# A change to a kernel

A Trainium2 kernel in raw Bass. Each change is traced through the code before it is run; then its result is given, and at the end why.

## The inputs

From the reference program:

~~~python
D_MODEL = 1024
BATCH = 1
SEQ = 128
DEPTH = 2
DEC_BATCH = 1
DEC_SEQ = 512
PAST_LEN = 128
GRID_W = 64
N_ATT_LAYERS = (DEPTH + 1) // 2
N_SSD_LAYERS = DEPTH // 2
EPS = 1e-6
MIX_W = D_MODEL
DA_HEADS = 4
DA_HD = 64
DA_QK_W = DA_HEADS * 2 * DA_HD
DA_V_W = DA_HEADS * 2 * DA_HD
POOL_W = MIX_W - DA_V_W
POOL_WINDOWS = (2, 4, 8, 16)
POOL_GROUPS = 4
POOL_GC = POOL_W // POOL_GROUPS
ATT_IN_W = 2 * DA_QK_W + DA_V_W + POOL_W
Q_BLOCK = 128
ROPE_THETA = 10000.0
ROPE_NF = DA_HD // 4
SSD_DI = 2 * D_MODEL
SSD_HEADDIM = 64
SSD_HEADS = SSD_DI // SSD_HEADDIM
SSD_GROUPS = 4
SSD_STATE = 128
SSD_CONV = 3
SSD_CHUNK = 128
SSD_XBC_W = SSD_DI + 2 * SSD_GROUPS * SSD_STATE
SSD_IN_W = SSD_DI + SSD_XBC_W + 2 * SSD_HEADS
D_FF = 2816
FFN_CONV = 3
kernel_name = "hybrid_diffusion_diffattn_pool_ssd_step"
~~~

The reference program's inputs, by name, type and shape:

~~~text
x_prompt: float32 [1, 128, 1024]
x_sample: float32 [1, 512, 1024]
cache_k: float32 [1, 1, 128, 4, 2, 64]
cache_v: float32 [1, 1, 128, 4, 128]
state_ssm_fwd: float32 [1, 1, 32, 64, 128]
state_ssm_bwd: float32 [1, 1, 32, 64, 128]
c: float32 [1, 1024]
c_ctx: float32 [1024]
ada_w: float32 [2, 1024, 6144]
ada_b: float32 [2, 6144]
norm_mix_g: float32 [2, 1024]
norm_ffn_g: float32 [2, 1024]
att_w_in: float32 [1, 1024, 2048]
att_lambda: float32 [1, 4, 64]
att_subln_g: float32 [1, 128]
pool_w: float32 [1, 4, 128, 128]
pool_scale: float32 [1, 512]
att_w_out: float32 [1, 1024, 1024]
ssd_w_in: float32 [1, 1024, 5184]
ssd_conv_w: float32 [1, 3, 3072]
ssd_conv_b: float32 [1, 3072]
ssd_dt_bias: float32 [1, 2, 32]
ssd_a_log: float32 [1, 2, 32]
ssd_d: float32 [1, 32]
ssd_norm_g: float32 [1, 2048]
ssd_w_out: float32 [1, 2048, 1024]
ffn_w_up: float32 [2, 1024, 5632]
ffn_conv_w: float32 [2, 3, 5632]
ffn_conv_b: float32 [2, 5632]
ffn_w_down: float32 [2, 2816, 1024]
final_norm_g: float32 [1024]
~~~

## The kernel

This version passes the check below. Parts that the changes do not touch are left out, as marked.

~~~python
import math
from contextlib import ExitStack
import numpy as np
import concourse.bass as bass
from concourse import mybir
F32 = mybir.dt.float32
F32R = mybir.dt.float32r
ALU = mybir.AluOpType
ACT = mybir.ActivationFunctionType
AXX = mybir.AxisListType.X
P = 128
D = 1024
KD = D // P
NP_, NS = 128, 512
W = NP_ + 2 + NS
# ... lines 16 to 19 left out
CHUNKS = 1 + NS // P
HEADS = 4
HD = 64
# ... lines 23 to 29 left out
EPS = 1e-6
LAM_INIT = 0.8 - 0.6 * math.exp(0.0)
# ... lines 32 to 45 left out
def chunk_col(c):
    return 0 if c == 0 else S0 + (c - 1) * P
PARAM_ROWS = (("c_ctx", 8), ("c", 8), ("norm_mix_g", 16), ("norm_ffn_g", 16), ("pool_scale", 4), ("att_subln_g", 1),
              ("ada_b", 96), ("ssd_norm_g", 16), ("ssd_conv_w", 72), ("ssd_conv_b", 24), ("ffn_conv_w", 264),
              ("ffn_conv_b", 88))
PARAM_AT = {}
# ... lines 52 to 55 left out
N_PARAM = _n
PARAM_TILES = -(-N_PARAM // P)
N_PAR_DMA = sum((PARAM_AT[n_] + r_ - 1) // P - PARAM_AT[n_] // P + 1 for n_, r_ in PARAM_ROWS)
N_PAR_DMA_0 = sum(PARAM_AT[n_] < P for n_, r_ in PARAM_ROWS)
def att_schedule():
    after = {}
# ... lines 62 to 64 left out
        def at(i, *ev):
            put(3 * h + 3 + i // 4, i % 4, *ev)
# ... lines 67 to 86 left out
    after[(15, 3)] = after.get((15, 3), []) + [("pwin", 3, 0), ("pout", 3), ("out", 0), ("out", 1)] + \
# ... lines 88 to 118 left out
    after = {}
# ... lines 120 to 171 left out
class Steps:
    def __init__(self, eng, sem):
        self.eng, self.sem, self.n, self.off = eng, sem, 0, 0
# ... lines 175 to 177 left out
    def wait(self):
        self.eng.wait_ge(self.sem, self.off + self.n)
# ... lines 180 to 187 left out
def build(nc, A, O):
    with ExitStack() as ctx:
        base = -(-nc.sbuf_base // 32) * 32
        top = [base]
        def at(name, shape, dt, offset):
            t = nc.alloc_sbuf_tensor_at(name, shape, dt, offset=offset)
            return t, offset + -(-4 * int(np.prod(shape[1:])) // 32) * 32
# ... lines 195 to 208 left out
        ident, m_le, m_ge, perm = (consts[:, i * P:(i + 1) * P] for i in range(4))
# ... lines 210 to 212 left out
        wdt_hi = fixed("wdt_hi", [P, KD, 64], F32R)
        wdt_lo = fixed("wdt_lo", [P, KD, 64], F32R)
        dtb_bc = fixed("dtb_bc", [P, 64])
        a_bc = fixed("a_bc", [P, 64])
        early_end = top[0]
        ones = fixed("ones", [P, P])
        par = fixed("par", [P, N_PARAM])
        mod = fixed("mod", [P, 96, 2])
        gain1 = fixed("gain1", [P, 4, KD, 2])
        small = fixed("small", [P, 64])
        d_bc = fixed("d_bc", [P, 32])
        h_at = top[0]
        h_hi = fixed("h_hi", [P, KD, W], F32R)
        h_lo = fixed("h_lo", [P, KD, W], F32R)
# ... lines 227 to 233 left out
        ada0 = [at(f"ada0_{i}", [P, 2, D], F32, g_at + i * 2 * D * 4)[0] for i in range(5)]
        ada_att = [at(f"ada_att{i}", [P, 2, D], F32, g_at + (2 * i + 1) * 4 * W * 4)[0] for i in range(2)]
# ... lines 236 to 240 left out
        ada1 = [fixed("ada1_0", [P, 2, D])] + \
            [at(f"ada1_{i}", [P, 2, D], F32, END - (4 - i) * ada_size)[0] for i in range(1, 4)]
# ... lines 243 to 245 left out
        sums0, _end = at("sums0", [P, W], F32, _end)
# ... lines 247 to 250 left out
        xT = fixed("xT", [P, KD, W])
        rest_at = top[0]
# ... lines 253 to 259 stand in the diff
        sv_ffn = tn[0][:, 0:KD * 32].rearrange("p (k c) -> p k c", c=32)
        ada_row = [a(f"ada_row{i}", [P, 2 * P]) for i in range(2)]
# ... lines 262 to 264 left out
        a = phase(rest_at, sv_at)
# ... lines 266 to 270 left out
        x_in = a("x_in", [P, CHUNKS, D])
        par_in = a("par_in", [P, PARAM_TILES, P])
        wdt = a("wdt", [P, KD, 64])
        lam_in = a("lam_in", [P, 4, HD])
        svec = a("svec", [P, KD, 2])
        a = phase(rest_at)
        a("_pad2", [P, 2 * W])
        a("_pad3", [P, CHUNKS, P])
        fg_bc = a("fg_bc", [P, D])
        y_out = [a(f"y_out{i}", [P, D]) for i in range(2)]
# ... lines 281 to 356 left out
        def h_at_k(n, k):
# ... lines 358 to 360 left out
            return h_hi[:, k, :], h_lo[:, k, :]
        scr_x = nc.dram_tensor("scr_x", (P, KD, W), F32, kind="Internal").ap()
# ... lines 363 to 377 left out
        def x_bank(c):
            return 4 if c % 2 == 0 else 2
        def bank(b, n=512, o=0):
            return ps[:, 512 * b + o:512 * b + o + n]
        def sem(name):
            return ctx.enter_context(nc.semaphore(name))
# ... lines 384 to 386 left out
        ada_att_in = [sem(f"ada_att_in{i}") for i in range(2)]
        ada1_in = [sem(f"ada1_in{i}") for i in range(4)]
# ... lines 389 to 395 stand in the diff
        k_stored, v_stored, acs_stored, st_in_dma, st_stored, fg_in = (sem(n) for n in (
            "k_stored", "v_stored", "acs_stored", "st_in_dma", "st_stored", "fg_in"))
# ... lines 398 to 402 left out
        dve_step = sem("dve_step")
        act_step = sem("act_step")
        par_ps = sem("par_ps")
        par_done = sem("par_done")
        svec_done = sem("svec_done")
        memset_done = sem("memset_done")
        xt_ps = sem("xt_ps")
        xt_done = sem("xt_done")
        wdt_hi_done = sem("wdt_hi_done")
        lam_e = sem("lam_e")
        abc_done = sem("abc_done")
        lam_s = sem("lam_s")
# ... lines 415 to 419 left out
        sq_added = sem("sq_added")
        y_added = sem("y_added")
        sq_ready = sem("sq_ready")
        ss_done = sem("ss_done")
        ms_done = sem("ms_done")
# ... lines 425 to 428 left out
        gain_done = sem("gain_done")
# ... lines 430 to 433 left out
        h_hi_done = sem("h_hi_done")
        h_ready = sem("h_ready")
# ... lines 436 to 490 left out
        def pcol(name, i=0):
            return par[:, PARAM_AT[name] + i:PARAM_AT[name] + i + 1]
# ... lines 493 to 495 left out
        def h_done(n, k):
            return h_ready, 8 * n + k + 1
# ... lines 498 to 522 left out
        def att_col(t):
            return (t % 3) * 512 + (t // 3) * P if t < 12 else 1536 + pool_group(t - 12) * P
# ... lines 525 to 532 left out
        w_att = A["att_w_in"][0].rearrange(kp, p=P)
# ... lines 534 to 551 left out
        def _(sp):
            def param_rows(first):
# ... lines 554 to 567 left out
                for name, rows in PARAM_ROWS:
                    r = 0
                    while r < rows:
                        i, p0 = divmod(PARAM_AT[name] + r, P)
                        m = min(rows - r, P - p0)
                        if (i == 0) == first:
                            sp.dma_start(par_in[p0:p0 + m, i, :], srcs[name][r:r + m, :]
                                         ).then_inc(par_dma if first else par_dma2, 16)
# ... lines 576 to 578 left out
            def ada(s):
                l, j = divmod(ADA_J[s // 4], 6)
                src = w_ada[l][:, 2 * (s % 4):2 * (s % 4) + 2, j * D:(j + 1) * D]
                if s < 8:
                    if s >= 5:
                        sp.wait_ge(ada_mm, s - 4)
                    sp.dma_start(ada0[s % 5][:, :, :], src).then_inc(ada0_in[s % 5], 16)
                elif s < 16:
                    if s < 10:
                        sp.wait_ge(ada_mm, 8)
                    else:
                        sp.wait_ge(att_mm, ATT_USE[("ada", (s - 10) // 2)] + 1)
                    sp.dma_start(ada_att[s % 2][:, :, :], src).then_inc(ada_att_in[s % 2], 16)
                else:
                    if s > 19:
                        sp.wait_ge(ada_mm, ada_done(s - 4))
                    if s == 19:
                        sp.wait_ge(sv_moved, 1)
                    sp.dma_start(ada1[s % 4][:, :, :], src).then_inc(ada1_in[s % 4], 16)
            def load(slot, t, src, k=KD):
                if not (isinstance(t, int) and t < 4):
                    sp.wait_ge(w_split, t - 3)
# ... lines 601 to 613 stand in the diff
            sp.dma_start(a_bc[:, :], A["ssd_a_log"][0].rearrange("a b -> (a b)").partition_broadcast(P)
# ... lines 615 to 624 stand in the diff
            sp.wait_ge(x_spilled, 16)
            sp.dma_start(rope[:, :, :], A["tables"][:, 4 * P:4 * P + 2 * NS].rearrange("p (a b) -> p a b", a=2)
                         ).then_inc(rope_in, 16)
# ... lines 628 to 630 left out
            load(0, 4, w_att[:, :, att_col(4):att_col(4) + P])
            ada(8)
            ada(9)
            sp.wait_ge(rb_done, 1)
            sp.dma_start(ck_in[:, :, :], A["cache_k"][0, 0].rearrange("t h c d -> t h (c d)")).then_inc(ck_dma, 16)
            for t in range(5, 16):
                load(t % 4, t, w_att[:, :, att_col(t):att_col(t) + P])
                for i, at_ in enumerate((6, 7, 9)):
                    if t == at_:
                        ada(10 + 2 * i)
                        ada(11 + 2 * i)
# ... lines 642 to 653 left out
            for t in range(16, 20):
                load(t % 4, t, w_ao[:, :, (t - 16) * P:(t - 15) * P])
# ... lines 656 to 739 left out
            for e in range(40):
                load(e % 4, T_E + e, w_ssd[:, :, ssd_col(e):ssd_col(e) + P])
                if e == 3:
                    sp.wait_ge(acc_free_dve, dve_accs(A_E - 1))
                    sp.dma_start(scr_x, xT[:, :, :]).then_inc(x_spilled, 16)
# ... lines 745 to 762 left out
            sp.dma_start(xT[:, :, :], scr_x).then_inc(x_back, 16)
# ... lines 764 to 810 left out
        def _(pe):
            mm, tr = nc.tensor.matmul, nc.tensor.transpose
# ... lines 813 to 836 left out
            def h_wait(n):
                def ready(k):
# ... lines 839 to 842 left out
                    pe.wait_ge(*h_done(n, k))
                return ready
            def ada_steps(steps, b=None):
                for s in steps:
                    raw_, sv = ada_bufs(s)
                    pe.wait_ge(*ada_landed(s))
                    if s == 0:
                        pe.wait_ge(svec_done, 2)
                    elif s % 4 == 0 and b is None:
                        pe.wait_ge(mod_done, s // 4)
                    if s == 16:
                        pe.wait_ge(sv_moved, 1)
                    for k in range(2):
                        for q in range(4):
                            ins = mm(bank(6 if b is None else b, 2 * P)[32 * q:32 * q + 32, :], sv[:, 2 * (s % 4) + k, :],
                                     raw_[:, k, 2 * P * q:2 * P * (q + 1)],
                                     start=k == 0 and (s % 4 == 0 if b is None else s % 2 == 0),
                                     stop=k == 1 and (s % 4 == 3 if b is None else s % 2 == 1))
                    if b is None:
                        ins.then_inc(ada_mm, 1)
                return ins
            def ada_turn(m, b=6):
                pe.wait_ge(ada_rows, m + 1)
                for j in range(2):
                    ins = tr(bank(b, P, j * P), ada_row_of(m)[:, j * P:(j + 1) * P], ident)
                return ins
# ... lines 869 to 878 stand in the diff
                ins.then_inc(ss_done, 1)
            def rb(src, pair=4):
                mm(bank(pair, P), ones[:, :], src[:, 0, :], start=True, stop=True)
                return mm(bank(pair + 1), ones[:, :], src[:, 1:CHUNKS, :], start=True, stop=True)
            def norm_rb(n):
# ... lines 884 to 891 stand in the diff
                    pe.wait_ge(xt_done, c - 1)
                b = x_bank(c)
# ... lines 894 to 908 stand in the diff
            for i in range(1, PARAM_TILES):
# ... lines 910 to 917 stand in the diff
                return ATT_BANK[key]
            def out_first(ks):
# ... lines 920 to 930 left out
            for ev in ATT:
                kind = ev[0]
                if kind == "mm":
                    _, t, q = ev
                    if q == 0:
                        begin(t, t)
# ... lines 937 to 943 stand in the diff
                        else:
                            pe.wait_ge(half_free, t)
                    if (t, q) == (0, 3):
# ... lines 947 to 954 stand in the diff
                    if q == 1:
                        ins.then_inc(half_done, 1)
# ... lines 957 to 964 left out
                if kind == "S":
# ... lines 966 to 971 left out
                    for half in range(2 if j else 1):
                        k0, n = (P + half * (KEYS // 2), KEYS // 2) if j else (0, P)
                        for c in range(2):
                            rows = slice(HD * c, HD * c + HD)
# ... lines 976 to 982 left out
                if kind == "ada":
                    ada_steps((8 + 2 * ev[1], 9 + 2 * ev[1]), b).then_inc(att_mm, 1)
# ... lines 985 to 1279 left out
            ss(4)
            for c in range(CHUNKS):
# ... lines 1282 to 1284 left out
                for k in range(KD):
                    ins = tr(bank(b + k // 4, P, (k % 4) * P), xT[:, k, chunk_col(c):chunk_col(c) + P], ident)
                ins.then_inc(fin_ps, 1)
        @block.scalar
        def _(act):
            A_ = nc.scalar.activation
            step = Steps(act, act_step)
            SCALE = HD ** -0.5
# ... lines 1293 to 1298 stand in the diff
            ins.then_inc(svec_done, 1)
# ... lines 1300 to 1315 stand in the diff
                A_(small[:, 8:13], small[:, 0:5], ACT.Sqrt).then_inc(root_done, 1)
            def high(n, k):
                act.wait_ge(gain_done, n + 1)
                hi, _ = h_at_k(n, k)
                for s_, cols in SEGS:
                    ins = A_(hi[:, cols], xT[:, k, cols], ACT.Copy, scale=gain1[:, n, k, s_:s_ + 1])
                ins.then_inc(h_hi_done, 1)
            def shift_high(n, after):
                act.wait_ge(mod_done, after)
# ... lines 1325 to 1339 stand in the diff
            for ev in ATT:
                kind = ev[0]
                if kind == "mm":
                    _, t, q = ev
                    if q == 3 and t < 12:
                        h, i = divmod(t, 3)
                        act.wait_ge(*acc_free(t))
                        buf = (q_raw, k_raw, v_raw)[i]
# ... lines 1348 to 1353 stand in the diff
                    b = att_wait(ev)
                    if h:
                        act.wait_ge(k_stored, 16 * h)
                    A_(kT[h % 2][:, NP_ + NS:], bank(b, P, P), ACT.Copy)
                    A_(k_out[:, :], bank(b, P), ACT.Copy).then_inc(att_free_act, 1)
                elif kind == "trv":
# ... lines 1360 to 1363 left out
                    A_(v_tok[h % 2][:, 0:CHUNKS, :], bank(b, CHUNKS * P, 3 * P), ACT.Copy).then_inc(att_free_act, 1)
                elif kind == "S":
                    _, h, j = ev
                    n = 5 * h + j
                    for c in range(2):
# ... lines 1369 to 1374 left out
                        A_(prob[j % 2][:, c, 0:P if j == 0 else KEYS], src, ACT.Exp, bias=small[:, i:i + 1],
                           scale=SCALE, accum_out=small[:, i + 4:i + 5]).then_inc(att_free_act, 1)
                elif kind == "T":
# ... lines 1378 to 1380 left out
                    A_(attT[j % 2][:, 0:n, :], bank(b, n * P, 3 * P), ACT.Copy).then_inc(att_free_act, 1)
                elif kind == "PV":
# ... lines 1383 to 1387 left out
                    A_(o_sb[:, col:col + P], bank(b, P), ACT.Copy).then_inc(att_free_act, 1)
                    if j == 4:
                        act.wait_ge(*att_end(ev))
                        A_(o_sq[:, 0:NP_], o_sb[:, 0:NP_], ACT.Square)
                        A_(o_sq[:, S0:S0 + NS], o_sb[:, S0:S0 + NS], ACT.Square).then_inc(o_sqd, 1)
# ... lines 1393 to 1395 left out
                elif kind == "rbO":
                    h = ev[1]
                    act.wait_ge(*att_end(ev))
                    A_(g_hi[:, h, :], o_nrm[:, :], ACT.Copy).then_inc(o_hi, 1)
                elif kind == "pool":
                    g = ev[1]
                    act.wait_ge(*att_end(ev))
                    act.wait_ge(att_mm, ATT_USE[("ada", 3)] + 1)
                    A_(g_hi[:, 4 + pool_group(g), :], pmul[:, :], ACT.Copy).then_inc(pool_hi, 1)
            def square(n, m, free, buf, before=False):
# ... lines 1406 to 1408 left out
                if isinstance(m, int) and m == 0:
                    act.wait_ge(ss_done, n)
                    buf = sums(n)
                else:
                    act.wait_ge(sq_added, 7 * (n - 1) if isinstance(m, int) and m < 2 else m + (7 * n - 9))
                A_(buf, xT_at(m), ACT.Square).then_inc(sq_ready, 1)
# ... lines 1415 to 1419 left out
            act.wait_ge(att_mm, ATT_USE[("ada", 3)] + 1)
            A_(sv_ffn[:, :, :], sv_in[:, :, :], ACT.Copy).then_inc(sv_moved, 1)
# ... lines 1422 to 1432 left out
            def ffn(l, t0, a0):
                wc = PARAM_AT["ffn_conv_w"] + l * 132
                n_ = 2 * l + 1
                for p, (m0, n) in enumerate(PARTS):
                    tp, ap = t0 + 2 * m0 + 8 * p, a0 + 2 * m0 + 8 * p
                    f0 = FT * l + m0
                    def pair(i):
                        for half, buf in enumerate((cg, cv)):
# ... lines 1441 to 1449 left out
                            for s_, cols in ((0, slice(0, S0)), (1, slice(S0, W))):
                                b_ = 24 + 2 * half + s_
                                ins = A_(buf[:, cols], acc(half)[:, cols], ACT.Identity, bias=small[:, b_:b_ + 1],
                                         scale=param_at(m + (wc + 44)))
# ... lines 1454 to 1458 left out
                        A_(dst, hm[:, :], ACT.Copy).then_inc(ffn_hi, 1)
# ... lines 1460 to 1472 left out
            for k in range(KD):
# ... lines 1474 to 1476 left out
                ins.then_inc(h_hi_done, 1)
            act.wait_ge(dtT_mm, 1)
            A_(dt_T[:, :], bank(6, W, 512 - HALF)[0:64, :], ACT.Copy).then_inc(dtT_copied, 1)
            act.wait_ge(x_spilled, 32)
# ... lines 1481 to 1485 left out
            def y_high(k):
# ... lines 1487 to 1489 left out
                A_(y_hi[:, k, :], yg[:, k, :], ACT.Copy, scale=pcol("ssd_norm_g", k)).then_inc(yn_hi, 1)
                if k >= 3:
                    act.wait_ge(y_added, k - 2)
                A_(y_squares(k), yg[:, k, :], ACT.Square).then_inc(y_sqd, 1)
# ... lines 1494 to 1496 left out
            for ev in SSD:
                kind = ev[0]
                if kind == "mm":
# ... lines 1500 to 1517 left out
                    A_(buf[:, :], acc(e % 2), ACT.Identity, bias=conv_row("ssd_conv_b", m),
                       scale=conv_row("ssd_conv_w", 24 + m)).then_inc(conv_id, 1)
# ... lines 1520 to 1525 left out
                elif kind == "dtT":
                    act.wait_ge(dt_xb, 1)
                    step(A_(dt_e, dt_x, ACT.Abs))
                    step.wait()
                    A_(dt_e, dt_e, ACT.Exp, scale=-1.0).then_inc(dt_exp, 1)
                elif kind == "acsT":
# ... lines 1532 to 1534 left out
                    A_(wst[:, :, :], wst[:, :, :], ACT.Exp).then_inc(acs_exp, 1)
# ... lines 1536 to 1550 left out
                elif kind == "init":
# ... lines 1552 to 1555 left out
                    A_(st_f[1][:, :] if d_ == 0 else st_b[:, 3, :], bank(b), ACT.Copy).then_inc(ssd_free_act, 1)
                elif kind == "seg":
                    n = 5 * g + ev[2]
                    c = ev[2]
                    for d_ in range(2):
# ... lines 1561 to 1566 left out
                        step.wait()
                        A_(R_[:, d_, :, :], R_[:, d_, :, :], ACT.Exp, scale=-1.0).then_inc(seg_exp, 1)
                elif kind == "stT":
                    for d_ in range(2):
# ... lines 1571 to 1573 left out
                        A_(st_out[:, :, :], bank(b).rearrange("p (q n) -> p q n", q=4), ACT.Copy
# ... lines 1575 to 1581 left out
            for hi, i, _, _, k0, k1 in H2_PADS:
                ins = A_(hi[:, i:i + k1 - k0, PADS], mod[:, 72 + k0:72 + k1, :], ACT.Copy)
            ins.then_inc(shift_hi, 1)
            for m in range(KD):
                square(3, m, (so_x, m + 1), sq[m % 2][:, :], before=m < 7)
                if m == 7:
                    A_(h_hi[:, 7, PADS], mod[:, 79, :], ACT.Copy).then_inc(shift_hi, 1)
            root(3)
            ffn(1, T_F1, A_F1)
            act.wait_ge(ms_done, 5)
            A_(small[:, 8:13], small[:, 0:5], ACT.Sqrt).then_inc(root_done, 1)
        @block.vector
        def _(dve):
            tt, ts, stt, cp = nc.vector.tensor_tensor, nc.vector.tensor_scalar, nc.vector.scalar_tensor_tensor, \
                nc.vector.tensor_copy
            step = Steps(dve, dve_step)
            RANGES = ((0, slice(0, NP_)), (1, slice(S0, S0 + NS)))
            f32 = lambda ap: ap.bitcast(F32)
# ... lines 1600 to 1611 stand in the diff
            def mod_out(m, b):
                i = 8 * ADA_J[m]
                dst = mod[:, i:i + 8, :].rearrange("p (q j) s -> p q j s", j=2)
                src = bank(b, 2 * P).rearrange("p (j q x) -> p q j x", j=2, q=4)[:, :, :, 0:2]
                bias = par[:, PARAM_AT["ada_b"] + i:PARAM_AT["ada_b"] + i + 8].rearrange("p (q j) -> p q j", j=2)
                return tt(dst, src, bc(bias, 3, 2), ALU.add)
# ... lines 1618 to 1620 left out
            def gain(n, after):
                ks = slice(0, KD)
# ... lines 1623 to 1625 left out
                g0, c0 = PARAM_AT[name] + 8 * l, l * 48 + j * 8
                stt(gain1[:, n, ks, :], mod[:, c0 + ks.start:c0 + ks.stop, :], 1.0,
# ... lines 1628 to 1634 stand in the diff
            def add_square(n, m, buf):
                dve.wait_ge(sq_ready, m + (8 * n - 7))
                if not (isinstance(m, int) and m == 1):
                    dve.wait_ge(sq_added, m + (7 * n - 8))
                tt(sums(n), sums(n), buf[:, :], ALU.add).then_inc(sq_added, 1)
            def low(n, k):
                dve.wait_ge(gain_done, n + 1)
                dve.wait_ge(h_hi_done, 8 * n + k + 1)
                hi, lo = h_at_k(n, k)
                for s_, cols in RANGES:
                    ins = stt(lo[:, cols], xT[:, k, cols], gain1[:, n, k, s_:s_ + 1], f32(hi[:, cols]), ALU.mult,
                              ALU.subtract)
                    (step(ins) if s_ == 0 else ins.then_inc(h_ready, 1))
            def shift_low(n):
# ... lines 1649 to 1651 left out
                tt(h_lo[:, :, PADS], mod[:, i:i + 8, :], f32(h_hi[:, :, PADS]), ALU.subtract).then_inc(shift_lo, 1)
            def root_row(n):
                inv_root(n)
                tt(diag[:, :, :], bc(ident, 1, CHUNKS), bc(small[:, 48:53], 2, P), ALU.mult).then_inc(diag_done, 1)
            def row(n):
# ... lines 1657 to 1659 left out
                for s_, cols in RANGES:
                    step(cp(rrow(n)[:, cols], bank(4, P) if s_ == 0 else bank(5)))
                step.wait()
            def scale(slot, n):
                step(tt(acc(slot), acc(slot), rrow(n)[:, :], ALU.mult))
                step.wait()
            def side_pads(slot):
                step(cp(acc_wide(slot)[:, 0:W + 2:W + 1], acc(slot)[:, PADS]))
            root_row(0)
# ... lines 1669 to 1699 stand in the diff
                for t_ in (pooled[0], o_nrm):
                    step(nc.vector.memset(t_[:, PADS], 0.0))
                step.wait()
# ... lines 1703 to 1707 left out
            def pool_in(p_, half):
                t, buf = 12 + p_, pb_in[p_ % 2]
                src = att_acc(t, half)
                if half == 0:
# ... lines 1712 to 1718 left out
                    step.wait()
# ... lines 1720 to 1726 left out
            for ev in ATT:
                kind = ev[0]
                if kind == "mm":
# ... lines 1730 to 1740 left out
                    if t == 0:
                        if q == 1:
                            continue
                        dve.wait_ge(x_spilled, 16)
                    for half in ((0, 1) if t == 0 else (q // 2,)):
                        cols = HALVES[half]
                        if half == 0 and t:
                            dve.wait_ge(half_done, t + 1)
                        else:
# ... lines 1750 to 1756 stand in the diff
                    d_ = ev[2]
                    r, nlo = (1 << d_) >> 1, window_at(d_)
                    nhi = 672 - (0 if d_ == 0 else nlo - 1)
                    s_ = pb[1 + (d_ - 1) % 2] if d_ else pb_in[ev[1] % 2]
                    if d_ == 0:
                        dve.wait_ge(half_free, 13 + ev[1])
                        dve.wait_ge(acc_free_dve, dve_accs(12 + ev[1]))
                        step.wait()
                    a0_, b0_ = (-1, 0) if d_ == 0 else (-r, r)
                    step(tt(pb[1 + d_ % 2][:, nlo:nhi], s_[:, nlo + a0_:nhi + a0_], s_[:, nlo + b0_:nhi + b0_], ALU.add))
                    step.wait()
                    continue
                if kind == "pout":
                    p_ = ev[1]
                    s_ = pb[1 + pool_group(p_) % 2]
# ... lines 1772 to 1775 left out
                    step(tt(out[:, 0:NP_], s_[:, 8:8 + NP_], inv_n[:, 0:NP_], ALU.mult))
                    step(tt(out[:, S0:S0 + NS], s_[:, 152:152 + NS], inv_n[:, NP_:], ALU.mult))
                    step.wait()
                    step(tt(out[:, 0:NP_], out[:, 0:NP_], pb_in[p_ % 2][:, 8:8 + NP_], ALU.subtract))
                    tt(out[:, S0:S0 + NS], out[:, S0:S0 + NS], pb_in[p_ % 2][:, 152:152 + NS], ALU.subtract
# ... lines 1781 to 1783 left out
                if kind == "ada":
                    b = att_wait(ev)
                    m, part = divmod(ev[1] + 4, 2)
                    if part == 0:
                        cp(ada_row_of(m)[:, :], bank(b, 2 * P)).then_inc(att_free_dve, 1)
                    else:
                        dve.wait_ge(*att_end(("ada", ev[1] - 1)))
                        tt(ada_row_of(m)[:, :], ada_row_of(m)[:, :], bank(b, 2 * P), ALU.add).then_inc(att_free_dve, 1)
# ... lines 1792 to 1800 left out
                if kind in ("rotq", "rotk"):
# ... lines 1802 to 1807 left out
                    step.wait()
                    tt(rtmp, bank(b), rope[:, 1, :], ALU.mult).then_inc(att_free_dve, 1)
                    step(tt(sam, sam, rope[:, 0, :], ALU.mult))
                    if kind == "rotq":
                        step(cp(qr[h % 2][:, 0:P], src[:, 0:P]))
                        step.wait()
                        step(tt(qr[h % 2][:, P:], sam, rtmp, ALU.add))
                        step.wait()
                        nc.vector.memset(small[:, 62:63], 0.0).then_inc(q_roped, 1)
                    else:
                        step(cp(kT[h % 2][:, 0:P], src[:, 0:P]))
                        step.wait()
                        step(tt(kT[h % 2][:, P:P + NS], sam, rtmp, ALU.add))
                        step.wait()
                        nc.vector.memset(small[:, 61:62], 0.0).then_inc(k_roped, 1)
                elif kind == "S":
                    _, h, j = ev
                    for c in range(2):
# ... lines 1826 to 1829 left out
                        step.wait()
                        ts(small[:, i:i + 1], small[:, 54 + c:55 + c], -HD ** -0.5, None, ALU.mult
                           ).then_inc(smax, 1)
                elif kind == "mix":
# ... lines 1834 to 1838 left out
                    step.wait()
# ... lines 1840 to 1843 left out
                    step.wait()
                    stt(att[j % 2][:, 0:n], prob[j % 2][:, 1, 0:n], small[:, 58:59], att[j % 2][:, 0:n], ALU.mult,
                        ALU.add).then_inc(att_a, 1)
                    dve.wait_ge(att_a, 5 * h + j + 1)
                    t_before[j % 2] = ATT_USE[("T", h, j)]
                elif kind == "ssO":
                    h = ev[1]
                    b = att_wait(ev)
                    ts(small[:, 32:37], bank(b, 5), 1.0 / P, EPS, ALU.mult, ALU.add).then_inc(att_free_dve, 1)
                    dve.wait_ge(o_root, h + 1)
                    step(nc.vector.reciprocal(small[:, 45:50], small[:, 40:45]))
                    step.wait()
# ... lines 1856 to 1859 left out
                elif kind == "rbO":
# ... lines 1861 to 1864 left out
                    for s_, cols in RANGES:
                        rbp = bank(b, P) if s_ == 0 else bank(b + 1)
                        ins = stt(o_nrm[:, cols], o_sb[:, cols], small[:, 22:23], rbp, ALU.mult, ALU.mult)
                        (step(ins) if s_ == 0 else ins.then_inc(att_free_dve, 1))
                    dve.wait_ge(o_hi, h + 1)
                    tt(g_lo[:, h, :], o_nrm[:, :], f32(g_hi[:, h, :]), ALU.subtract).then_inc(g_ready, 1)
                elif kind == "pool":
# ... lines 1872 to 1878 left out
                    tt(g_lo[:, 4 + pool_group(g), :], pmul[:, :], f32(g_hi[:, 4 + pool_group(g), :]), ALU.subtract).then_inc(g_ready, 1)
            def col(t_, m):
                return t_[:, m, :] if isinstance(m, int) else t_[:, bass.ds(m, 1), :]
            def residual(l, j, m, slot):
                for s_, cols in RANGES:
# ... lines 1884 to 1889 left out
                    (step(ins) if s_ == 0 else ins.then_inc(acc_free_dve, 1))
# ... lines 1891 to 1908 left out
            def ffn(l, t0, a0):
# ... lines 1910 to 1914 left out
                step.wait()
                step(tt(nws[:, :], nws[:, :], par[:, wc + 88:wc + 132], ALU.subtract))
                root_row(n_)
                for p, (m0, n) in enumerate(PARTS):
# ... lines 1919 to 1924 left out
                    def pair(i):
                        for half, buf in enumerate((cg, cv)):
# ... lines 1927 to 1933 left out
                            ts(small[:, 24 + 2 * half:26 + 2 * half], acc(half)[:, PADS], nw, pcol_at(m + bc_), ALU.mult,
                               ALU.add).then_inc(ffn_v, 1)
# ... lines 1936 to 1938 left out
                            step.wait()
                            stt(buf[:, :], src[:, 2:W + 2], pcol_at(m + (wc + 88)), buf[:, :], ALU.mult,
                                ALU.add).then_inc(acc_free_dve, 1)
# ... lines 1942 to 1949 left out
                        tt(col(g_lo, i), hm[:, :], f32(col(g_hi, i)), ALU.subtract).then_inc(f_ready, 1)
# ... lines 1951 to 1983 left out
            dve.wait_ge(gain_done, 3)
            def low_2(k):
                dve.wait_ge(h_hi_done, 16 + k + 1)
                for s_, cols in RANGES:
                    ins = stt(h_lo[:, k, cols], tn[k % 2][:, cols], modc(1, 0, k, s_), f32(h_hi[:, k, cols]),
                              ALU.add, ALU.subtract)
                    (step(ins) if s_ == 0 else ins.then_inc(h_ready, 1))
            for k in range(KD):
                if k >= 2:
                    dve.wait_ge(*h_done(2, k - 2))
                for s_, cols in RANGES:
                    rbp = bank(4, P) if s_ == 0 else bank(5)
                    ins = stt(tn[k % 2][:, cols], xT[:, k, cols], gain1[:, 2, k, s_:s_ + 1], rbp, ALU.mult, ALU.mult)
                    (step(ins) if s_ == 0 else ins.then_inc(t_done, 1))
# ... lines 1998 to 2002 left out
            dve.wait_ge(x_spilled, 32)
            c64 = lambda ap: ap.rearrange("p (c x) -> p c x", c=CHUNKS)
            def chain(ins):
                step(ins)
                step.wait()
# ... lines 2008 to 2011 left out
            def time_steps(e):
# ... lines 2013 to 2021 left out
                elif e == 2:
# ... lines 2023 to 2025 left out
                    tt(da3, dt[:, :, :], bc(a_bc[:, :], 1, CHUNKS), ALU.mult).then_inc(da_done, 1)
# ... lines 2027 to 2032 left out
            def y_low(k):
# ... lines 2034 to 2037 left out
                if k:
                    if k > 1:
                        dve.wait_ge(y_added, k - 1)
                    tt(y_sums[:, :], y_sums[:, :], y_squares(k), ALU.add).then_inc(y_added, 1)
# ... lines 2042 to 2056 left out
            for ev in SSD:
# ... lines 2058 to 2077 left out
                if kind == "dtT":
                    b = ssd_wait(ev)
                    tt(c64(dt_x), c64(bank(b, 320)), bc(dtb_bc[:, :], 1, CHUNKS), ALU.add).then_inc(ssd_free_dve, 1)
# ... lines 2081 to 2084 left out
                if kind == "sum":
                    b = ssd_wait(ev + (0,))
                    cp(acs[:, :, :], c64(bank(b, 320))).then_inc(ssd_free_dve, 1)
                    b = ssd_wait(ev + (1,))
                    cp(dec[:, :, :], c64(bank(b, 320))).then_inc(ssd_free_dve, 1)
# ... lines 2090 to 2241 left out
        for at, n in ((0, NP_), (NP_, NS)):
# ... lines 2243 to 2245 left out
def kernel(**inputs):
# ... lines 2247 to 2251 left out
    for name, a in [(n, inputs[n]) for n in _INS] + [("tables", table), ("inv_n", inv_n)]:
        a = np.ascontiguousarray(a)
        arrays[f"in_{name}"] = a
        A[name] = nc.dram_tensor(f"in_{name}", a.shape, mybir.dt.from_np(a.dtype), kind="ExternalInput").ap()
# ... lines 2256 to 2260 left out
~~~

## The check

Each version is built for the chip and then run in the instruction-level simulator with its race detector on. The run must end, and the outputs must be finite and agree with the reference within bounds. A version can fail by a data race, a semaphore race, a deadlock, NaN or inf, wrong values, a read of memory that it has not written, or a refusal by the build. The simulator fills memory that was never written with NaN and refuses most reads of bytes that still belong to an earlier tile.

## Change 1, to the kernel above

~~~diff
--- before.py
+++ after.py
@@ -253,7 +253,7 @@
         a = phase(rest_at)
         sq = [a(f"sq{i}", [P, W]) for i in range(2)]
         diag = a("diag", [P, CHUNKS, P])
-        x_sqs = at("x_sqs", [P, KD, P], F32, rest_at)[0]
+        x_sqs = at("x_sqs", [P, D], F32, rest_at)[0]
         tn = [a(f"tn{i}", [P, W]) for i in range(2)]
         cg, cv, sg, hm = (a(n, [P, W]) for n in ("cg", "cv", "sg", "hm"))
         rbs = a("rbs", [P, W])
@@ -389,7 +389,7 @@
         consts_in, par_dma, x_dma, bcast_in, wdt_in, ones_done = (sem(n) for n in
                                                        ("consts_in", "par_dma", "x_dma", "bcast_in", "wdt_in", "ones_done"))
         x_chunk = [sem(f"x_chunk{c}") for c in range(CHUNKS)]
-        par_dma2, x_sqd, x_summed = sem("par_dma2"), sem("x_sqd"), sem("x_summed")
+        par_dma2, hs_hi_done, hs_ready = sem("par_dma2"), sem("hs_hi_done"), sem("hs_ready")
         x_spilled, x_back, rope_in, ck_dma, cv_dma0, cv_dma1 = (sem(n) for n in (
             "x_spilled", "x_back", "rope_in", "ck_dma", "cv_dma0", "cv_dma1"))
         inv_in = sem("inv_in")
@@ -601,13 +601,17 @@
                 sp.dma_start(raw[slot][:, 0:k, :], src).then_inc(raw_in[slot], 16)
             sp.dma_start(consts[:, :], A["tables"][:, 0:4 * P]).then_inc(consts_in, 16)
             assert param_rows(True) == N_PAR_DMA_0
-            for s in range(4):
+            for s in range(3):
                 ada(s)
-            for t in range(2):
-                load(t, t, w_att[:, :, att_col(t):att_col(t) + P])
+            load(0, 0, w_att[:, :, att_col(0):att_col(0) + P])
+            ada(3)
             assert param_rows(False) == N_PAR_DMA - N_PAR_DMA_0
             for s in range(4, 8):
                 ada(s)
+            load(1, 1, w_att[:, :, att_col(1):att_col(1) + P])
+            sp.wait_ge(xt_done, CHUNKS)
+            sp.dma_start(scr_x, xT[:, :, :]).then_inc(x_spilled, 16)
+            load(2, 2, w_att[:, :, att_col(2):att_col(2) + P])
             sp.dma_start(lam_in[:, :, :], A["att_lambda"][0].partition_broadcast(P)).then_inc(bcast_in, 16)
             sp.dma_start(dtb_bc[:, :], A["ssd_dt_bias"][0].rearrange("a b -> (a b)").partition_broadcast(P)
                          ).then_inc(bcast_in, 16)
@@ -615,10 +619,7 @@
                          ).then_inc(bcast_in, 16)
             sp.dma_start(d_bc[:, :], A["ssd_d"][0].partition_broadcast(P)).then_inc(bcast_in, 16)
             sp.dma_start(wdt[:, :, :], w_ssd[:, :, DI + 3072:DI + 3072 + 64]).then_inc(wdt_in, 16)
-            sp.wait_ge(xt_done, CHUNKS)
-            sp.dma_start(scr_x, xT[:, :, :]).then_inc(x_spilled, 16)
-            for t in range(2, 4):
-                load(t, t, w_att[:, :, att_col(t):att_col(t) + P])
+            load(3, 3, w_att[:, :, att_col(3):att_col(3) + P])
             sp.dma_start(pmat[:, :, :], A["pool_w"][0].rearrange("g c d -> c g d")).then_inc(pmat_in, 16)
             sp.wait_ge(*h_done(0, KD - 1))
             sp.wait_ge(mod_done, 2)
@@ -869,10 +870,7 @@
             def burst(m):
                 ada_steps(range(4 * m, 4 * m + 4))
             def ss(n):
-                if n == 0:
-                    pe.wait_ge(x_summed, CHUNKS)
-                else:
-                    pe.wait_ge(sq_added, 7 * n)
+                pe.wait_ge(sq_added, 7 * n)
                 for c in range(CHUNKS):
                     ins = mm(bank(7, 1, c), sums(n)[:, chunk_col(c):chunk_col(c) + P], ones[:, 0:1], start=True,
                              stop=True)
@@ -884,8 +882,6 @@
                 pe.wait_ge(diag_done, n + 1)
                 rb(diag).then_inc(rb_done, 1)
             pe.wait_ge(consts_in, 16)
-            pe.wait_ge(par_dma, 16 * N_PAR_DMA_0)
-            tr(bank(0, P), par_in[:, 0, :], ident).then_inc(par_ps, 1)
             def x_turn(c):
                 pe.wait_ge(x_chunk[c], 16)
                 if c >= 2:
@@ -894,15 +890,16 @@
                 for k in range(KD):
                     ins = tr(bank(b + k // 4, P, (k % 4) * P), x_in[:, c, k * P:(k + 1) * P], ident)
                 ins.then_inc(xt_ps, 1)
-            x_turn(0)
-            x_turn(1)
+            for c in range(3):
+                x_turn(c)
+            pe.wait_ge(par_dma, 16 * N_PAR_DMA_0)
+            tr(bank(0, P), par_in[:, 0, :], ident).then_inc(par_ps, 1)
+            x_turn(3)
+            x_turn(4)
             pe.wait_ge(par_done, 1)
-            ada_steps((0,))
-            x_turn(2)
-            x_turn(3)
-            ada_steps((1,))
-            x_turn(4)
-            ss(0)
+            ada_steps((0, 1))
+            pe.wait_ge(xt_done, CHUNKS)
+            norm_rb(0)
             ada_steps((2, 3))
             ada_turn(0, b=0).then_inc(ada_cols, 1)
             pe.wait_ge(par_dma2, 16 * (N_PAR_DMA - N_PAR_DMA_0))
@@ -910,8 +907,7 @@
                 m = min(P, N_PARAM - i * P)
                 ins = tr(bank(1, m, (i - 1) * P), par_in[0:m, i, :], ident[0:m, 0:m])
             ins.then_inc(par_ps, 1)
-            norm_rb(0)
-            ada_steps((4, 5))
+            ada_steps((4,))
             def att_begin(key):
                 if ATT_PREV[key] is not None:
                     pe.wait_ge(*att_end(ATT_PREV[key]))
@@ -937,7 +933,7 @@
                     half, cols = q // 2, HALVES[1 - q // 2 if t == 0 else q // 2]
                     if q == 2:
                         if t == 0:
-                            ada_steps((6, 7))
+                            ada_steps((5, 6, 7))
                             ada_turn(1, b=0).then_inc(ada_cols, 1)
                             pe.wait_ge(par_done, 2)
                             pe.wait_ge(shift_lo, 1)
@@ -947,8 +943,11 @@
                         pe.wait_ge(x_spilled, 16)
                     out = att_acc(t, 1 - half if t == 0 else half)
                     for k in range(4 * (q % 2), 4 * (q % 2) + 4):
-                        if t == 0 and half == 0:
-                            pe.wait_ge(*h_done(0, k))
+                        if t == 0:
+                            if half == 0:
+                                pe.wait_ge(hs_ready, k + 1)
+                            else:
+                                pe.wait_ge(*h_done(0, k))
                         x_hi, x_lo = h_at_k(0, k)
                         for i, (w, x) in enumerate(((w_hi, x_hi), (w_hi, x_lo), (w_lo, x_hi))):
                             ins = mm(out, w[t % 2][:, k, :], x[:, cols], start=k == 0 and i == 0, stop=k == KD - 1 and i == 2)
@@ -1293,6 +1292,12 @@
             for c in range(CHUNKS):
                 src = A["x_prompt"][0] if c == 0 else A["x_sample"][0, (c - 1) * P:c * P, :]
                 act.dma_start(x_in[:, c, :], src).then_inc(x_chunk[c], 16)
+            def x_square(c):
+                act.wait_ge(x_chunk[c], 16)
+                return A_(x_sqs[:, :], x_in[:, c, :], ACT.Square, accum_out=small[:, c:c + 1])
+            for c in range(3):
+                step(x_square(c))
+                step.wait()
             act.wait_ge(par_done, 1)
             for s_, name in enumerate(("c_ctx", "c")):
                 ins = A_(svec[:, :, s_], par[:, PARAM_AT[name]:PARAM_AT[name] + KD], ACT.Silu)
@@ -1300,16 +1305,11 @@
             act.wait_ge(svec_done, 1)
             act.wait_ge(memset_done, 1)
             A_(sv_in[:, :, 0:2], svec[:, :, :], ACT.Copy).then_inc(svec_done, 1)
+            step(x_square(3))
+            step.wait()
+            x_square(4).then_inc(ss_done, 1)
             act.wait_ge(memset_done, 1)
             act.wait_ge(ones_done, 1)
-            for c in range(CHUNKS):
-                act.wait_ge(xt_ps, c + 1)
-                cols = slice(chunk_col(c), chunk_col(c) + P)
-                A_(xT[:, :, cols], bank(x_bank(c), D).rearrange("p (k i) -> p k i", i=P), ACT.Copy).then_inc(xt_done, 1)
-                act.wait_ge(xt_done, c + 1)
-                if c:
-                    act.wait_ge(x_summed, c)
-                A_(x_sqs[:, :, :], xT[:, :, cols], ACT.Square).then_inc(x_sqd, 1)
             SEGS = ((0, slice(0, NP_)), (1, slice(S0, S0 + NS)))
             def root(n):
                 act.wait_ge(ms_done, n + 1)
@@ -1325,15 +1325,19 @@
                 i = (n // 2) * 48 + 24 * (n % 2)
                 A_(h_hi[:, :, PADS], mod[:, i:i + 8, :], ACT.Copy).then_inc(shift_hi, 1)
             root(0)
-            for k in range(KD):
-                high(0, k)
+            act.wait_ge(gain_done, 1)
+            act.wait_ge(xt_done, CHUNKS)
+            for (s_, cols), done in zip(SEGS[::-1], (hs_hi_done, h_hi_done)):
+                for k in range(KD):
+                    A_(h_hi[:, k, cols], xT[:, k, cols], ACT.Copy, scale=gain1[:, 0, k, s_:s_ + 1]).then_inc(done, 1)
             shift_high(0, 2)
-            act.wait_ge(wdt_in, 16)
-            A_(wdt_hi[:, :, :], wdt[:, :, :], ACT.Copy).then_inc(wdt_hi_done, 1)
-            act.wait_ge(bcast_in, 64)
-            A_(a_bc[:, :], a_bc[:, :], ACT.Exp).then_inc(abc_done, 1)
-            act.wait_ge(lam_s, 1)
-            A_(small[:, 18:20], small[:, 16:18], ACT.Exp).then_inc(lam_e, 1)
+            def late_constants():
+                act.wait_ge(wdt_in, 16)
+                A_(wdt_hi[:, :, :], wdt[:, :, :], ACT.Copy).then_inc(wdt_hi_done, 1)
+                act.wait_ge(bcast_in, 64)
+                A_(a_bc[:, :], a_bc[:, :], ACT.Exp).then_inc(abc_done, 1)
+                act.wait_ge(lam_s, 1)
+                A_(small[:, 18:20], small[:, 16:18], ACT.Exp).then_inc(lam_e, 1)
             def att_wait(key):
                 act.wait_ge(att_mm, ATT_USE[key] + 1)
                 return ATT_BANK[key]
@@ -1348,6 +1352,8 @@
                         for s_, cols in SEGS:
                             ins = A_(buf[:, cols], buf[:, cols], ACT.Identity, bias=buf[:, NP_ + s_:NP_ + s_ + 1])
                         ins.then_inc(raw_ready, 1)
+                        if t == 0:
+                            late_constants()
                     continue
                 if kind == "trk":
                     h = ev[1]
@@ -1600,12 +1606,13 @@
             step(nc.vector.memset(xT[:, :, PADS], 0.0))
             step(nc.vector.memset(rrow_att[:, PADS], 1.0))
             nc.vector.memset(sv_in[:, :, :], 0.0).then_inc(memset_done, 1)
-            dve.wait_ge(par_ps, 1)
-            cp(par[:, 0:P], bank(0, P)).then_inc(par_done, 1)
             for c in range(CHUNKS):
-                dve.wait_ge(x_sqd, c + 1)
-                nc.vector.tensor_reduce(sums0[:, chunk_col(c):chunk_col(c) + P], x_sqs[:, :, :].rearrange("p k i -> p i k"),
-                                        AXX, ALU.add).then_inc(x_summed, 1)
+                if c == 3:
+                    dve.wait_ge(par_ps, 1)
+                    cp(par[:, 0:P], bank(0, P)).then_inc(par_done, 1)
+                dve.wait_ge(xt_ps, c + 1)
+                cp(xT[:, :, chunk_col(c):chunk_col(c) + P], bank(x_bank(c), D).rearrange("p (k i) -> p k i", i=P)
+                   ).then_inc(xt_done, 1)
             def ada_row_out(m):
                 dve.wait_ge(ada_mm, ada_done(4 * m + 3))
                 cp(ada_row_of(m)[:, 0:2 * P], bank(6, 2 * P)).then_inc(ada_rows, 1)
@@ -1628,7 +1635,7 @@
                     bc(par[:, g0 + ks.start:g0 + ks.stop], 2, 2), ALU.add, ALU.mult).then_inc(gain_done, 1)
             def inv_root(n):
                 dve.wait_ge(ss_done, n + 1)
-                ts(small[:, 0:5], bank(7, 5), 1.0 / D, EPS, ALU.mult, ALU.add).then_inc(ms_done, 1)
+                ts(small[:, 0:5], bank(7, 5) if n else small[:, 0:5], 1.0 / D, EPS, ALU.mult, ALU.add).then_inc(ms_done, 1)
                 dve.wait_ge(root_done, n + 1)
                 step(nc.vector.reciprocal(small[:, 48:53], small[:, 8:13]))
                 step.wait()
@@ -1669,31 +1676,36 @@
             ada_row_out(0)
             mod_evac(0, 0)
             gain(0, 1)
+            dve.wait_ge(xt_done, CHUNKS)
+            for (s_, cols), high_done, done in zip(RANGES[::-1], (hs_hi_done, h_hi_done), (hs_ready, h_ready)):
+                for k in range(KD):
+                    dve.wait_ge(high_done, k + 1)
+                    stt(h_lo[:, k, cols], xT[:, k, cols], gain1[:, 0, k, s_:s_ + 1], f32(h_hi[:, k, cols]), ALU.mult,
+                        ALU.subtract).then_inc(done, 1)
             dve.wait_ge(par_ps, 2)
             cp(par[:, P:N_PARAM], bank(1, N_PARAM - P)).then_inc(par_done, 1)
             row(0)
-            for k in range(KD):
-                low(0, k)
             ada_row_out(1)
             mod_evac(1, 0)
             dve.wait_ge(mod_done, 2)
             shift_low(0)
-            dve.wait_ge(bcast_in, 64)
-            step(tt(lam_in[:, 0, :], lam_in[:, 0, :], lam_in[:, 1, :], ALU.mult))
-            step(tt(lam_in[:, 2, :], lam_in[:, 2, :], lam_in[:, 3, :], ALU.mult))
-            step.wait()
-            step(nc.vector.tensor_reduce(small[:, 16:17], lam_in[:, 0, :], AXX, ALU.add))
-            nc.vector.tensor_reduce(small[:, 17:18], lam_in[:, 2, :], AXX, ALU.add).then_inc(lam_s, 1)
-            dve.wait_ge(wdt_hi_done, 1)
-            step(tt(wdt_lo[:, :, :], wdt[:, :, :], f32(wdt_hi[:, :, :]), ALU.subtract))
-            step(ts(small[:, 22:23], pcol("att_subln_g"), 1.0 - LAM_INIT, None, ALU.mult))
-            dve.wait_ge(abc_done, 1)
-            step(ts(a_bc[:, :], a_bc[:, :], -1.0, None, ALU.mult))
-            dve.wait_ge(lam_e, 1)
-            step(tt(small[:, 20:21], small[:, 19:20], small[:, 18:19], ALU.subtract))
-            step.wait()
-            step(ts(small[:, 21:22], small[:, 20:21], -LAM_INIT, None, ALU.add))
-            step.wait()
+            def late_constants():
+                dve.wait_ge(bcast_in, 64)
+                step(tt(lam_in[:, 0, :], lam_in[:, 0, :], lam_in[:, 1, :], ALU.mult))
+                step(tt(lam_in[:, 2, :], lam_in[:, 2, :], lam_in[:, 3, :], ALU.mult))
+                step.wait()
+                step(nc.vector.tensor_reduce(small[:, 16:17], lam_in[:, 0, :], AXX, ALU.add))
+                nc.vector.tensor_reduce(small[:, 17:18], lam_in[:, 2, :], AXX, ALU.add).then_inc(lam_s, 1)
+                dve.wait_ge(wdt_hi_done, 1)
+                step(tt(wdt_lo[:, :, :], wdt[:, :, :], f32(wdt_hi[:, :, :]), ALU.subtract))
+                step(ts(small[:, 22:23], pcol("att_subln_g"), 1.0 - LAM_INIT, None, ALU.mult))
+                dve.wait_ge(abc_done, 1)
+                step(ts(a_bc[:, :], a_bc[:, :], -1.0, None, ALU.mult))
+                dve.wait_ge(lam_e, 1)
+                step(tt(small[:, 20:21], small[:, 19:20], small[:, 18:19], ALU.subtract))
+                step.wait()
+                step(ts(small[:, 21:22], small[:, 20:21], -LAM_INIT, None, ALU.add))
+                step.wait()
             def att_zeros():
                 for t_ in (pb[0], pb[1], pb[2]):
                     step(nc.vector.memset(t_[:, :], 0.0))
@@ -1750,7 +1762,8 @@
                             dve.wait_ge(mm_done, t + 1)
                         tt((q_raw, k_raw, v_raw)[i][:, cols], att_acc(t, half), rrow_att[:, cols], ALU.mult
                            ).then_inc((half_free, acc_free_dve)[half], 1)
-                    if t == 0:
+                    if (t, q) == (1, 1):
+                        late_constants()
                         att_zeros()
                     continue
                 if kind == "pwin":
~~~

### Trace

1. The hunks in diff order.
- `x_sqs` becomes `[P, D]` at `rest_at`. It stays 4096 B.
- Semaphores `x_sqd`, `x_summed` go; `hs_hi_done`, `hs_ready` come.
- SP: `load(1)` moves behind `ada(7)`, the spill to `scr_x` moves ahead of the broadcasts, and loads 2 and 3 split around them.
- PE: `ss(0)` goes. Order is now x_turn 0–2, par transpose (bank 0), x_turn 3–4, ada 0–1, `norm_rb(0)` (banks 4, 5), ada 2–3, turn 0, par rest (bank 1), ada 4.
- PE, tile 0: `ada_steps((5, 6, 7))` at q 2. The first half waits `hs_ready`, the second `h_done`.
- ACT: squares come from `x_in` with `accum_out=small[:, c:c+1]`, the last raises `ss_done`. xT copies leave ACT. `h_hi` is written by segment, and the late constants follow tile 0.
- DVE: copies xT out of PSUM. `inv_root(0)` reads `small`. `h_lo` is written by segment before the par copy and `row(0)`. Late constants and `att_zeros` move to (1, 1).

2. Start-up order: can PE and DVE block each other? PE's `x_turn(2)` waits `xt_done` 1, `x_turn(3)` waits 2 and `x_turn(4)` waits 3. DVE copies chunks 0, 1, 2, then takes `par_ps` 1, then chunks 3 and 4. PE issues the par transpose after `x_turn(2)`, before `x_turn(3)`, so both orders match. Chunk 2 reuses banks 4, 5 after the chunk 0 copy is counted; chunk 3 reuses banks 2, 3 after chunk 1; chunk 4 reuses 4, 5 after chunk 2. No bank is written while read.

3. Is the DVE copy legal? It has one PSUM input, fp32, into SBUF, over `bank(x_bank(c), D)`. The PSUM page limits VectorE to one PSUM tensor input, and there is one. The destination columns exclude `PADS`, which the memset filled.

4. Are the sums right? The old `ss` put, at partition p and column c of bank 7, the sum over features for token p of chunk c. `x_in[:, c, :]` holds that token on partition p and 1024 features along the free dim, so `small[:, c]` has the same value. For c = 0..3 `step` and `step.wait()` separate the writes to `x_sqs`; c = 4 raises `ss_done`. At `ss_done` 1 all five columns have landed. DVE scales `small[:, 0:5]` in place and raises `ms_done`; ACT's Sqrt waits on it. Each `x_square` waits `x_chunk[c]`, so no unwritten byte is read.

5. `ss_done` now has two raisers, ACT first and PE's `ss(n)` from n = 1. Could PE's increment satisfy DVE's wait for 1? `ss(1)` waits `sq_added` 7, and `square(1, 0)` waits `ss_done` 1 and sits behind the attention phase. The increments are ordered, so no mixture arises.

6. Removed waits. `ss(0)` formerly gave PE, through ACT's `ones_done`, its order behind the writer of `ones`. `rb(diag)` now reads `ones` after `diag_done` 1. DVE raises that after `root_done` 1, which comes from ACT's `root(0)`, placed after `act.wait_ge(ones_done, 1)`. The path survives. `norm_rb(0)` overwrites banks 4, 5 after `xt_done` 5.

7. Deadlock on the SP side? SP at s = 5, 6, 7 waits `ada_mm` 1, 2, 3. PE gives 2 after steps 0, 1, then needs `diag_done`, which needs ACT's x_square 3, 4 and DVE. None needs an SP transfer after `ada(4)`. Steps 2, 3 bring `ada_mm` to 4. `ada_steps((4,))` waits `mod_done` 1, which DVE raises from turn 0. Step 5's slot 0 is reloaded after `ada_mm` 1. The loop is open.

8. Segment counts. `hs_hi_done` and `hs_ready` run 1..8, then `h_hi_done` and `h_ready` 1..8, so later users at 8n + k + 1 keep their numbers. Trips: k = 0 waits 1, k = 4 waits 5, k = 7 waits 8. `HALVES[1]` lies in the sample columns if HALF is at or past S0; HALF's definition is left out, but near half of W = 642 it is past 130. The second half waits `h_done(0, k)` and, for the pads, `shift_lo`.

9. Is bank 1 still protected? Formerly PE's first half of tile 0 waited `h_done`, which DVE raised after `cp(par[:, P:N_PARAM], bank(1, N_PARAM - P))` and `row(0)`. Now `hs_ready` comes before both. `out` is `att_acc(0, 1)`; if that lay in bank 1, the matmuls would overwrite parameters not yet copied. The definition of `att_acc` is left out. Printed hints: `ada_turn(1, b=0)` runs between the halves, so `att_acc(0, 1)` is not bank 0. At q 2 a later tile waits `half_free` t, so half 1 reuses the bank of the previous tile's half 0: a rotation over three banks. At tile 0, q 2, PE waits `par_done` 2 immediately before writing `att_acc(0, 0)`; that guard fits half 0 being on bank 1 and half 1 elsewhere, though `shift_lo` alone would also imply it. A start at bank 0 would instead place half 1 on bank 1 and give a collision. This stays open, leaning towards safe.

10. `row(0)` still reads banks 4, 5 on DVE. PE's next writes there belong to later attention events, after DVE's tile 0 evacuation, which follows `row(0)`.

11. Late constants. ACT enters after `raw_ready` of tile 0 and stops at `lam_s`, raised by DVE at (1, 1). DVE gets there after the half 0 evacuation of tile 1, which needs PE's `half_done` 2. Nothing printed makes that need ACT; the splitter of the weights is left out. DVE then waits `wdt_hi_done`, `abc_done`, `lam_e`, which ACT gives in order: wdt copy, Exp, then Exp after `lam_s`. SP delivers `bcast_in` 64 and `wdt_in` 16 after `xt_done` only. No cycle.

12. Do `wdt` and `lam_in` survive longer? SP's attention loads were already unordered with the old late constants: they waited `h_done(0, 7)` and `mod_done` 2, both met earlier. New intermediate writers are DVE and ACT on `q_raw` and `k_raw`. The addresses of `q_raw` and `k_raw` are left out. `att_zeros`, which may share bytes, moved behind `late_constants()` on the same engine, with step waits between. The results, `small[:, 21:23]`, `a_bc`, `wdt_hi` and `wdt_lo`, are used by later head and SSD events.

13. Spill: `scr_x` is read from xT after `xt_done` 5, and DVE's tile 0 write waits `x_spilled` 16, as printed. ACT's and DVE's reads of xT for h precede it through `hs_ready` and `h_ready`.

14. Weighing. Everything traceable closes. The riskiest access is the first-half matmul of tile 0 against DVE's bank 1 read; the closing hint is the q 2 `pe.wait_ge(par_done, 2)`, if it marks bank 1 as half 0's. If not, a data race on bank 1 comes first. The forecast is a pass, with a race as the chief alternative.

Verdict before the run: it passes the check (chance of passing: 62 in 100).

### Result

The version passed the check.

## Why change 1 passed

A near version failed with a data race:

~~~text
RaceCondition: Single-core race (core 0)
WRITE(pb1_144) without proper synchronization with prior op WRITE(wdt_116) that updates wdt_in to 16, but this WRITE only waited on wdt_in >= 0. The prior op is SDMA packets on HWDGE queue of SP (qSPDynamicHW) engines 0,1,2,3,4,5,6,7,8,9,10,11,12,13,14,15 (#33 on engine 0).
Prior Instruction I-227 :  SP DMACopy out=[dt.float32@wdt_116_set:[[512, 128], [64, 8], [1, 64]]] in=[dt.float32@in_ssd_w_in_set+5120:[[5184, 128], [663552, 8], [1, 64]]] queue=qSPDynamicHW mode=Copy oob_is_err=True cce_op=AluOpType.bypass single_packet=False ant_dge_precooked=True  update:S[wdt_in]+=16
[cut]
~~~

From that version to this one:

~~~diff
--- before.py
+++ after.py
@@ -1763,8 +1763,7 @@
                         tt((q_raw, k_raw, v_raw)[i][:, cols], att_acc(t, half), rrow_att[:, cols], ALU.mult
                            ).then_inc((half_free, acc_free_dve)[half], 1)
-                    if t == 0:
-                        att_zeros()
                     if (t, q) == (1, 1):
                         late_constants()
+                        att_zeros()
                     continue
                 if kind == "pwin":
~~~

The change moves DVE's late constants into the attention loop, so the zeroing of the pool buffers could have come before them. `att_zeros()` clears `pb[0]`, `pb[1]` and `pb[2]`, and the message shows that `pb1` shares bytes with `wdt`, which SP fills by DMA with `.then_inc(wdt_in, 16)`.

In the passing version `late_constants()` runs before `att_zeros()` at `(t, q) == (1, 1)`. It contains `dve.wait_ge(wdt_hi_done, 1)`; ACT raises that after `act.wait_ge(wdt_in, 16)`, so the DMA has landed. DVE's read of `wdt` for `wdt_lo` also comes first, and its `step.wait()` calls follow.

The near version called `att_zeros()` under `if t == 0:`, before any such wait. Its message says the write to `pb1_144` "only waited on wdt_in >= 0" against the DMA into `wdt_116`. In the kernel before the change the same call stood under `if t == 0:`, protected because the late constants then ran ahead of the attention loop.

The rule, from the message and from the DMA page of the Trainium skill, is that the full count of 16 shows the data landed. The chip itself was not run.

The trace in hindsight. Step 12 decided it, with `att_zeros` "moved behind `late_constants()` on the same engine", but as a possibility ("may share bytes"); step 14 ranked bank 1 above it.

False, step 11: "after `xt_done` only". SP's program order also puts `ada(5)` to `ada(7)` first, with waits on `ada_mm` 1, 2 and 3; no cycle results.

Steps 9 and 10 rested on the left-out `att_acc` and attention banks, and step 12 left the place of `q_raw` open. The pass settles step 9's doubt for the simulator: no conflict on bank 1 was reported. The near message settles that `pb1` and `wdt` overlap.

To carry over. When constant set-up is moved later past a buffer clear, check whether the cleared buffer shares bytes with a DMA target, and that the clearing engine has first waited, directly or through another engine, on that DMA's full count.
